# A change to a kernel

A Trainium2 kernel in raw Bass. Each change is traced through the code before it is run; then its result is given, and at the end why.

## The inputs

From the reference program:

~~~python
D_MODEL = 1024
BATCH = 1
SEQ = 2048
DEPTH = 1
RW_HEADS = 8
RW_HEAD_DIM = 64
RW_WIDTH = RW_HEADS * RW_HEAD_DIM
DECAY_LORA = 64
AAA_LORA = 64
GATE_LORA = 128
GN_EPS = 64e-5
NSA_HEADS = 8
NSA_KV_HEADS = 2
NSA_HEAD_DIM = 64
NSA_WIDTH = NSA_HEADS * NSA_HEAD_DIM
NSA_KV_WIDTH = NSA_KV_HEADS * NSA_HEAD_DIM
CMP_BLOCK = 32
CMP_STRIDE = 16
SEL_BLOCK = 64
N_SELECT = 8
WINDOW = 512
Q_BLOCK = 128
N_NSA_BRANCH = 3
FORCE_SCORE = 1e6
NEG_INF = -1e30
N_GROUPS = 4
EXPERTS_PER_GROUP = 8
N_EXPERTS = N_GROUPS * EXPERTS_PER_GROUP
TOP_K = 2
D_EXPERT = 512
ROW_BLOCK = 128
PLE_DIM = 256
NORM_EPS = 1e-6
RW_SIZES = (RW_WIDTH, RW_WIDTH, RW_WIDTH, DECAY_LORA, AAA_LORA, GATE_LORA)
REST_SIZES = (NSA_WIDTH, NSA_KV_WIDTH, NSA_KV_WIDTH, NSA_KV_WIDTH, NSA_KV_WIDTH,
              NSA_KV_WIDTH, NSA_KV_WIDTH, N_NSA_BRANCH * NSA_HEADS, D_MODEL, D_MODEL)
RW_IN = 3 * RW_WIDTH + DECAY_LORA + AAA_LORA + GATE_LORA
kernel_name = 'hybrid_rwkv7_nsa_hiermoe_block'
~~~

The reference program's inputs, by name, type and shape:

~~~text
x: float32 [1, 2048, 1024]
p: float32 [1, 1, 2048, 256]
g_mix: float32 [1, 1024]
w_in: float32 [1, 1024, 5144]
mu_shift: float32 [1, 1792]
rw_w0: float32 [1, 512]
rw_w2: float32 [1, 64, 512]
rw_a0: float32 [1, 512]
rw_a2: float32 [1, 64, 512]
rw_g2: float32 [1, 128, 512]
rw_k_k: float32 [1, 512]
rw_k_a: float32 [1, 512]
rw_r_k: float32 [1, 8, 64]
rw_ln_w: float32 [1, 512]
rw_ln_b: float32 [1, 512]
cmp_pos_k: float32 [1, 32, 64]
cmp_pos_v: float32 [1, 32, 64]
cmp_k_w1: float32 [1, 2048, 64]
cmp_k_w2: float32 [1, 64, 64]
cmp_v_w1: float32 [1, 2048, 64]
cmp_v_w2: float32 [1, 64, 64]
nsa_gate_b: float32 [1, 24]
w_up_rwkv: float32 [1, 512, 1024]
w_up_nsa: float32 [1, 512, 1024]
w_out: float32 [1, 1024, 1024]
g_ffn: float32 [1, 1024]
w_group: float32 [1, 1024, 4]
b_group: float32 [1, 4]
w_router: float32 [1, 1024, 32]
b_router: float32 [1, 32]
w_exp_gate_up: float32 [1, 32, 1024, 1024]
w_exp_down: float32 [1, 32, 512, 1024]
w_ple_proj: float32 [1, 256, 1024]
g_ple_norm: float32 [1, 1024]
g_ple_gate_in: float32 [1, 1024]
w_ple_gate: float32 [1, 1024, 1024]
g_final: float32 [1024]
~~~

## The kernel

This version passes the check below. Parts that the changes do not touch are left out, as marked.

~~~python
from contextlib import ExitStack
import math
import numpy as np
import concourse.bass as bass
from concourse import mybir
F32 = mybir.dt.float32
F32R = mybir.dt.float32r
I32 = mybir.dt.int32
ALU = mybir.AluOpType
ACT = mybir.ActivationFunctionType
AX = mybir.AxisListType
P = 128
D = 1024
S = 2048
DC = D // P
NT = S // P
NB = S // 512
HD = 64
# ... lines 19 to 23 left out
NSA_HEADS, KV_HEADS = 8, 2
Q_PER_KV = NSA_HEADS // KV_HEADS
# ... lines 26 to 30 left out
NEG = -1e30
# ... lines 32 to 42 left out
        self.eng, self.sem, self.base, self.n = eng, sem, 0, 0
# ... lines 44 to 49 left out
    def link(self, ins):
        self.mark(ins)
        self.wait()
    def loop(self, i, per):
        self.before, self.per = self.n, per
# ... lines 55 to 61 left out
    def sb(self, name, shape, dt=F32):
        return self.ctx.enter_context(self.nc.sbuf_tensor(f"{self.name}_{name}", shape, dt))
    def ps(self, name, shape, dt=F32):
        return self.ctx.enter_context(self.nc.psum_tensor(f"{self.name}_{name}", shape, dt))
    def sem(self, name):
        sem = self.ctx.enter_context(self.nc.semaphore(f"{self.name}_{name}"))
        self.numbers.append(sem.num)
        return sem
# ... lines 70 to 90 left out
def products(pe, dst, lhsT, rhs, start, stop):
    one = lambda a, b, first, last: pe.matmul(dst, a.bitcast(F32R), b.bitcast(F32R), start=first, stop=last)
    one(lhsT[0], rhs[0], start, False)
    one(lhsT[0], rhs[1], False, False)
    return one(lhsT[1], rhs[0], False, stop)
def cols(v, c):
    return v.rearrange("(c p) -> p c", c=c)
def build_identity(pool, ident, seen):
    pool.memset(ident[:, :], 0.0).then_inc(seen, 1)
    pool.wait_ge(seen, 1)
    pool.affine_select(out=ident[:, :], in_=ident[:, :], compare_op=ALU.not_equal, fill=1.0, base=0,
# ... lines 102 to 116 left out
class Fill:
    def __init__(self):
        self.jobs, self.tile_no, self.turn_no = [], {}, {}
        self.jobs += [("turn", 0, i) for i in range(2 * QCH)]
        for q in range(NQ):
            for j in range(N_COLS):
                self.jobs.append(("cols", q, j))
                i = j - N_RW - 14
                if q + 1 < NQ and 0 <= i < 2 * QCH:
                    self.jobs.append(("turn", q + 1, i))
        self.at = {job: n for n, job in enumerate(self.jobs)}
        for n, job in enumerate(self.jobs):
            table = self.turn_no if job[0] == "turn" else self.tile_no
            table[n] = len(table)
        self.first, steps = [], 0
        for kind, _, _ in self.jobs:
            self.first.append(steps)
            steps += 4 if kind == "turn" else 3 * DC
# ... lines 135 to 140 left out
        at = self.first[lead]
# ... lines 142 to 145 left out
        for upto, goal in ((SLOTS * (QCH - 1) - 4, self.first[self.at[("cols", 1, N_RW)]]),
# ... lines 147 to 149 left out
            n, begin, done = upto - done, at, upto
            for s in range(n):
                end = begin + (goal - begin) * (s + 1) // n
# ... lines 153 to 163 left out
def stage_front(nc, A, Z, x_t, early):
    H = RW_HEADS
    F = Fill()
    last_turn = [F.at[("turn", q, 2 * QCH - 1)] for q in range(NQ)]
# ... lines 168 to 170 left out
    with ExitStack() as ctx:
        st = Stage(nc, ctx, "fr")
# ... lines 173 to 263 left out
        def _(sync):
# ... lines 265 to 289 left out
            def ended(n, kind, q, j):
                if kind == "turn":
# ... lines 292 to 375 left out
        def _(pool):
# ... lines 377 to 384 left out
            keep_where(ident[:, :], [[-1, P]], 0, 1, ALU.not_equal, 1.0)
# ... lines 386 to 413 left out
            for at in (0, -B16):
                keep_where(sq[:, :, :].rearrange("p i (s d) -> p i s d", s=2), [[-B32, PAIRS], [-1, 2], [0, HD]], at, 1, ALU.not_equal, 1.0)
            for i in range(4):
                for s in range(2):
                    keep_where(low_rows[:, :], [[0, 1]], -(i * B32 + B16 + s), 1, ALU.not_equal, -1.0)
# ... lines 419 to 435 left out
        def _(pe):
            at = [0, 0]
            def step():
# ... lines 439 to 441 left out
                if at_step == 0:
# ... lines 443 to 449 left out
                    if kind == "turn":
# ... lines 451 to 457 left out
                if kind == "turn":
# ... lines 459 to 692 left out
        def _(act):
# ... lines 694 to 710 left out
            def ended(n, kind, q, j):
                act.wait_ge(filled, n + 1)
                if kind == "turn":
# ... lines 714 to 750 left out
            def decays(c):
# ... lines 752 to 754 left out
                for i in range(PAIRS):
                    ins = act.activation(sg[:, i, :], cb[:, 0, i * P:(i + 1) * P], ACT.Sigmoid, bias=par[:, W0, i:i + 1])
# ... lines 757 to 760 left out
                for i in range(PAIRS):
                    ins = act.activation(aa[:, i, :], cb[:, 1, i * P:(i + 1) * P], ACT.Sigmoid, bias=par[:, A0, i:i + 1])
# ... lines 763 to 772 left out
            def norm_roots(c, post):
# ... lines 774 to 779 left out
                if post >= 0:
                    ins = act.activation(nv[:, 1, :], cb[:, 1, CH:2 * CH], ACT.Sqrt, bias=eps[:, 0:1], scale=1.0 / HD)
# ... lines 782 to 870 left out
            act.activation(nv[:, 1, :], cb[:, 1, CH:2 * CH], ACT.Sqrt, bias=eps[:, 0:1], scale=1.0 / HD).then_inc(nv_ok, 1)
        @block.vector
        def _(dve):
# ... lines 874 to 892 left out
            def ended(n, kind, q, j):
                if kind == "turn":
# ... lines 895 to 1123 left out
                                             eb[own, 0, 0:PAIRS * HD].rearrange("p (i d) -> p i d", i=PAIRS), ALU.add))
                v.wait()
                dve.tensor_tensor(state[:, :, :], state[:, :, :], wide(dec[:, k, 1, :], HD), ALU.mult).then_inc(s_ok, 1)
                if more:
                    diagonal(nxt)
                for _ in range(5):
                    slot()
            for c in range(NCH):
                chunk(c)
            inverse_norms(NCH)
            scale_keys(NCH, NCH - 2)
            affine(NCH - 2)
            add_bonus(NCH - 2)
            gated(NCH - 2)
            center(NCH - 1)
            inverse_norms(NCH + 1)
            scale_keys(NCH + 1, NCH - 1)
            affine(NCH - 1)
            add_bonus(NCH - 1)
            gated(NCH - 1)
CMP_BLOCK, CMP_STRIDE, SEL_BLOCK, N_SELECT, WINDOW = 32, 16, 64, 8, 512
N_CMP = (S - CMP_BLOCK) // CMP_STRIDE + 1
N_SEL = S // SEL_BLOCK
HIGHEST = 3e38
WIN, SEL = 0, 1
RUN = 1024
class Plan:
    Y_RING, FRONTS_APART, TABLE_STEPS = 3, 7, 8
    def __init__(self):
        pairs = [(t, g) for t in reversed(range(NT)) for g in range(KV_HEADS)]
        ahead = 2
        self.units = [(t, g, WIN) for t, g in pairs[:ahead]]
        for n, (t, g) in enumerate(pairs):
            if n + ahead < len(pairs):
                self.units.append((*pairs[n + ahead], WIN))
            self.units.append((t, g, SEL))
        self.at = {unit: u for u, unit in enumerate(self.units)}
        self.first, self.block = [], []
        for u, (t, g, b) in enumerate(self.units):
            self.first.append(len(self.block))
            for kb in range(self.low(u), t + 1):
                self.block.append((u, kb))
        self.n = len(self.block)
        self.first.append(self.n)
        f = self.first
        self.small = self.at[WINDOW // P + 1, KV_HEADS - 1, SEL] + 1
        self.runs_at, self.run_end, self.begin, self.last = {}, [], [], []
        total = 0
        for u in range(len(self.units)):
            width = self.width(u)
            runs = [(h, at, min(RUN, width - at)) for at in range(0, width, RUN) for h in range(Q_PER_KV)]
            begin, end = self.place_of_runs(u)
            if u:
                begin = max(begin, self.last[u - 1])
            for i, (h, at, wide) in enumerate(runs):
                step = max(begin + i * max(end - begin, 1) // len(runs), self.taken(u, at, wide) - 1)
                self.runs_at.setdefault(step, []).append((total, u, h, at, wide, at + wide == width))
                if i == 0:
                    self.begin.append(step)
                total += 1
            self.last.append(step)
            self.run_end.append(total)
        self.out_step = [0] * len(pairs)
        later = self.n + 2 * self.FRONTS_APART
        for n in reversed(range(len(pairs))):
            t, g = pairs[n]
            u = self.at[t, g, SEL]
            later = min(self.begin[u] - (self.TABLE_STEPS if self.reused(u) else 4 if t else 2), later - self.FRONTS_APART)
            self.out_step[n] = later
        self.out_step[0] = max(self.out_step[0], 6)
        self.pe, self.act, self.dve, self.pool = {}, {}, {}, []
        put = lambda table, step, *what: table.setdefault(step, []).append(what)
        marks, pool = [], []
        for n, (t, g) in enumerate(pairs):
# ... lines 1198 to 1204 stand in the diff
        for u, (t, g, b) in enumerate(self.units):
            marks.append((f[u + 1] + 2, 3, u, "back", t, 2 * g + b))
        for t in range(NT):
            marks.append((f[self.at[t, 1, SEL] + 1] + 3, 4, NT - t, "turn_y", t, 0))
        self.pool = [what[3:] for what in sorted(pool)]
        self.misc = {}
        for step, _, _, kind, t, k in sorted(marks):
            if kind == "exps":
                put(self.act, step, kind, t, k)
                continue
            if kind == "inverse":
                put(self.dve, step, kind, t, k)
                continue
            self.misc[kind, t, k] = len(self.misc)
            put(self.pe, step, kind, t, k)
            put(self.act, step, kind, t, k)
            put(self.dve, step, kind, t, k)
        self.tail = 6
        for t, g in pairs:
            if t + self.Y_RING < NT:
                assert self.misc["turn_y", t + self.Y_RING, 0] < min(self.misc["out", t, g], self.misc["back", t, 2 * g + WIN])
    def low(self, u):
        t, _, b = self.units[u]
        return max(0, t - WINDOW // P) if b == WIN else 0
    def width(self, u):
        return (self.units[u][0] + 1 - self.low(u)) * P
    def home(self, u):
        t, _, b = self.units[u]
        if u >= self.small:
            return ((0, 0), (1, 2 * (WINDOW + P)), (1, WINDOW + P), (1, 0))[(u - self.small) % 4]
        return u % 2, RUN * (u // 2 % 2) if b == SEL and t < RUN // P else 0
    def taken(self, u, at, wide):
        side, column = self.home(u)
        need = 0
        for v in range(u):
            other, start = self.home(v)
            end = min(column + at + wide, start + self.width(v))
            if other == side and max(column + at, start) < end:
                need = max(need, self.first[v] + (end - start + P - 1) // P)
        return need
    def table_free(self, u):
        column, ends = self.home(u)[1], [0]
        for v in range(u):
            start = self.home(v)[1]
            if self.units[v][2] == SEL and max(column, start) < min(column + self.width(u), start + self.width(v)):
                ends.append(self.run_end[v])
        return max(ends)
    def reused(self, u):
        return 5 <= u < len(self.units) and self.units[u][2] == self.units[u - 2][2] == SEL and self.units[u][0] >= RUN // P
    def place_of_runs(self, u):
        f = self.first
        if u == 0:
            return -1, 0
        if u >= self.small + 2:
            return f[u - 2], f[u - 1]
        if u >= self.small:
            half = (f[self.small] + f[self.small - 1]) // 2
            return (f[u - 1], half) if u == self.small else (half, f[u - 1])
        if self.reused(u):
            return f[u - 2] + RUN // P - 1, f[u] - 2
        if self.reused(u + 1):
            return f[u - 1], min(f[u] - 2, f[u - 1] + RUN // P - 1)
        if u > self.at[RUN // P, KV_HEADS - 1, SEL]:
            return (f[u - 1], (2 * f[u] + f[u - 1]) // 3) if u % 2 == 0 else (self.last[u - 1] + 1, f[u] - 2)
        return f[u - 1], f[u] - 2
    def out_is_first(self, t, g):
        return self.misc["out", t, g] < self.misc["back", t, 2 * g + WIN]
def stage_nsa(nc, A, Z, shared, early):
    G, R = KV_HEADS, Q_PER_KV
    outer = ExitStack()
    with outer:
        kp = Stage(nc, outer, "at")
        k_hi, k_lo = (kp.sb(n, [P, 2, G, S]) for n in ("k_hi", "k_lo"))
# ... lines 1278 to 1283 left out
        F = Plan()
# ... lines 1285 to 1291 left out
        qf = take(QF * R * P).rearrange("p (k h t) -> p k h t", k=QF, h=R)
        t_cmp, keep_t, force_t = take(256), take(64), take(64)
        t_win, rows_ok = kp.sb("t_win", [P, WK]), kp.sb("rows_ok", [P, 1])
        overlap, pair = kp.sb("overlap", [P, N_SEL]), kp.sb("pair", [P, HD])
        q_raw = kp.sb("q_raw", [P, G, R, P])
        q_s = kp.sb("q_s", [P, 2, G, R, P])
        q_in, q_high, q_ok = (kp.lasting_sem(n, Z["whole"]) for n in ("q_in", "q_high", "q_ok"))
        qf_in = [kp.lasting_sem(f"qf_in{k}", Z["whole"]) for k in range(QF)]
        def q_rows(t, g):
            return Z["z"][ROW_Q + g * R * HD:ROW_Q + (g + 1) * R * HD, :].rearrange("(h d) s -> d h s", d=HD)[:, :, t * P:(t + 1) * P]
# ... lines 1302 to 1320 left out
        with ExitStack() as ctx:
# ... lines 1322 to 1328 left out
            hid = st.sb("hid", [HD, 2, G, N_CMP])
# ... lines 1330 to 1374 left out
            def _(pool):
# ... lines 1376 to 1386 left out
                masked(t_win[:, :], [[-1, WK]], WINDOW, 1, NEG)
                masked(t_win[:, :], [[1, WK]], -1, -1, NEG)
                step(pool.iota(t_cmp[:, :], [[CMP_STRIDE, 256]], base=-S, channel_multiplier=-1, allow_small_or_imprecise_dtypes=True))
                step(pool.tensor_scalar(t_cmp[:, :], t_cmp[:, :], 0.5 * (CMP_BLOCK - 1), 1.0, ALU.add, ALU.mult))
                masked(t_cmp[:, :], [[-CMP_STRIDE, 256]], S - (CMP_BLOCK - 1), 1, NEG)
# ... lines 1392 to 1400 left out
                step(pool.memset(overlap[:, :], 1.0))
                masked(overlap[:, :], [[-4, N_SEL]], 0, 1, 0.5)
                masked(overlap[:, :], [[-4, N_SEL]], 1, 1, 0.0)
                masked(overlap[:, :], [[4, N_SEL]], 2, -1, 0.5)
                masked(overlap[:, :], [[4, N_SEL]], 3, -1, 0.0)
                step(pool.memset(pair[:, :], 0.0))
                for d in range(2):
                    masked(pair[:, :], [[-1, HD]], -d * HD, 1, 1.0, ALU.not_equal)
# ... lines 1409 to 1411 left out
            def _(pe):
# ... lines 1413 to 1426 left out
                for a in range(2):
# ... lines 1428 to 1431 left out
                    both = acc[0:HD, a, 0:G * P].rearrange("p (g j) -> p g j", g=G)[:, :, 0:N_CMP]
                    pe.wait_ge(in_kv[a], 32)
                    for l in range(HALF):
                        ins = pe.matmul(both, w1[:, a, l, :], kv[:, a, :, l:l + CMP_STRIDE * (N_CMP - 1) + 1:CMP_STRIDE],
# ... lines 1436 to 1439 left out
                for g in range(G):
                    pe.matmul(out[:, 0:N_CMP], w2_k[:, g, :], hid[:, 0, g, :], start=(g == 0), stop=(g == G - 1))
                for g in range(G):
                    ins = pe.matmul(out[0:N_CMP, (2 + g) * P:(2 + g) * P + HD], hid[:, 1, g, :], w2_v[:, :],
                                    start=True, stop=True)
                ins.then_inc(out_made, 1)
                for n in range(4, 8):
                    turn_v(n)
                pe.wait_ge(in_g, 32)
                for t in range(NT):
                    ins = pe.transpose(gp[:, t * N_GATE:(t + 1) * N_GATE], g_raw[:, t * P:(t + 1) * P],
                                       ident[0:N_GATE, 0:N_GATE])
                ins.then_inc(g_made, 1)
            @block.scalar
            def _(act):
                def high(i):
                    br, g = i // G, i % G
                    act.wait_ge(in_k[i], 32)
                    act.copy(k_hi[:, br, g, :].bitcast(F32R), key_rows(i)).then_inc(k_high, 1)
                load_kv(act, 1)
                act.dma_start(w2_v[:, :], A["cmp_v_w2"][0]).then_inc(in_w, 16)
                act.wait_ge(w2_clear, 1)
                for g in range(G):
                    act.dma_start(w2_k[:, g, g * HD:(g + 1) * HD], A["cmp_k_w2"][0]).then_inc(in_w, 16)
                act.wait_ge(pos_made, 2)
                for a in range(2):
                    act.copy(pos_p[:, a:a + 1], out[0:HD, POS + a:POS + a + 1]).then_inc(pos_ok, 1)
                def hidden(a):
                    act.wait_ge(hid_made, a + 1)
                    act.wait_ge(pos_ok, a + 1)
                    for g in range(G):
                        act.activation(hid[:, a, g, :], acc[0:HD, a, g * P:g * P + N_CMP], ACT.Gelu_apprx_tanh,
                                       bias=pos_p[:, a:a + 1]).then_inc(hid_ok, 1)
                def values(n):
                    act.wait_ge(turned, n + 1)
                    act.copy(v2[:, n // 4, n % 4 * 4:n % 4 * 4 + 4, :, 0:HD].bitcast(F32R),
                             tp[:, n % 4, :].rearrange("p (t g d) -> p t g d", t=4, g=G)).then_inc(v_high, 1)
                hidden(0)
                for n in range(4):
                    values(n)
                high(0)
                high(1)
                hidden(1)
                for n in range(4, 8):
                    values(n)
                high(2)
                high(3)
                act.wait_ge(g_ok, 1)
                act.activation(gates[:, :, :], gates[:, :, :], ACT.Sigmoid).then_inc(g_done, 1)
                act.wait_ge(g_done, 1)
            @block.vector
            def _(dve):
                def low(i):
                    br, g = i // G, i % G
                    dve.wait_ge(k_high, i + 1)
                    dve.tensor_tensor(k_lo[:, br, g, :].bitcast(F32R), key_rows(i), k_hi[:, br, g, :], ALU.subtract).then_inc(k_ok, 1)
                def value_rests(n):
                    dve.wait_ge(v_high, n + 1)
                    at = (slice(None), n // 4, slice(n % 4 * 4, n % 4 * 4 + 4), slice(None))
                    dve.tensor_tensor(v2[at + (slice(HD, P),)].bitcast(F32R), tp[:, n % 4, :].rearrange("p (t g d) -> p t g d", t=4, g=G),
                                      v2[at + (slice(0, HD),)], ALU.subtract).then_inc(v_ok, 1)
                for n in range(4):
                    value_rests(n)
                low(0)
                low(1)
                dve.wait_ge(out_made, 1)
                dve.tensor_copy(kcmp[:, 0:N_CMP], out[:, 0:N_CMP]).then_inc(out_ok, 1)
                for g in range(G):
                    dve.tensor_copy(vcmp[0:N_CMP, g, :], out[0:N_CMP, (2 + g) * P:(2 + g) * P + HD]).then_inc(out_ok, 1)
                for n in range(4, 8):
                    value_rests(n)
                dve.wait_ge(g_made, 1)
                dve.tensor_tensor(gates[:, :, :], gp[:, :].rearrange("p (t n) -> p t n", t=NT),
                                  gate_b[:, :].rearrange("p (o n) -> p o n", o=1).to_broadcast([P, NT, N_GATE]),
                                  ALU.add).then_inc(g_ok, 1)
                low(2)
                low(3)
                dve.wait_ge(out_ok, 3)
        with ExitStack() as ctx:
            st = Stage(nc, ctx, "aq")
            pc, pct = st.sb("pc", [P, R, P]), st.sb("pct", [P, R, P])
            cst = st.sb("cst", [P, 3, R])
            imp, imp2 = st.sb("imp", [P, N_SEL]), st.sb("imp2", [P, N_SEL])
            SELS = 6
            sel = st.sb("sel", [P, SELS, N_SEL])
            top = st.sb("top", [P, 8])
            tg = st.sb("tg", [P, S])
            sc_even, sc_odd = st.sb("sc_even", [P, R, WK]), st.sb("sc_odd", [P, R, S])
            UR = 8
            least, total = st.sb("least", [P, UR, 2, R]), st.sb("total", [P, UR, R])
            weight = st.sb("weight", [P, R])
            PT = 3
            p_hi, p_lo = st.sb("p_hi", [P, PT, R, P]), st.sb("p_lo", [P, PT, R, P])
            oT = st.sb("oT", [P, R, P])
            y, yT = st.sb("y", [P, Y, G, R, HD]), st.sb("yT", [P, NSA_W // P, P])
            s_bank, t_bank = st.ps("s_bank", [P, 2, RUN]), st.ps("t_bank", [P, 2, 512])
            o_bank, misc = st.ps("o_bank", [P, 512]), st.ps("misc", [P, 512])
            tabs = st.sem("tabs")
            s_made, s_read, exp_ok, turned, hi_ok, lo_ok, pv_made, ot_ok = (
                st.sem(n) for n in ("s_made", "s_read", "exp_ok", "turned", "hi_ok", "lo_ok", "pv_made", "ot_ok"))
# ... lines 1540 to 1545 stand in the diff
            STEPS = range(-F.lead, F.n + F.tail)
            order = lambda t: NT - 1 - t
            front_no = lambda t, g: G * order(t) + g
            def sc_of(u):
                side, column = F.home(u)
                return (sc_even, sc_odd)[side][:, :, column:column + F.width(u)]
            @block.sync
            def _(sync):
                load_raw(sync, 2)
                for o in range(QF, NT):
                    sync.wait_ge(misc_made, F.misc["scores", NT - 1 - o + QF, G - 1] + 1)
                    load_qf(sync, o)
                    load_raw(sync, o)
            @block.gpsimd
            def _(pool):
                n = [0]
                def step(ins):
                    ins.then_inc(tabs, 1)
                    n[0] += 1
                    pool.wait_ge(tabs, n[0])
                def masked(t, pattern, base, cm, fill, op=ALU.is_ge):
                    step(pool.affine_select(out=t, in_=t, compare_op=op, fill=fill, base=base,
                                            pattern=pattern, channel_multiplier=cm))
                def take_q(t):
                    pool.wait_ge(s_made, F.run_end[F.at[t + 2, G - 1, SEL]])
                    split_q(pool, order(t))
                def normalise(t, g):
                    f = front_no(t, g)
                    pool.wait_ge(inv_ok, f + 1)
# ... lines 1575 to 1580 stand in the diff
                    pool.wait_ge(sel_ok, f + 1)
                    u = F.at[t, g, SEL]
                    column = F.home(u)[1]
                    if F.table_free(u):
                        pool.wait_ge(s_read, F.table_free(u))
                    pool.tensor_tensor(tg[:, column:column + keys].rearrange("p (n b) -> p n b", n=blocks),
                                       t_sel[:, S - t * P:S - t * P + keys].rearrange("p (n b) -> p n b", n=blocks),
                                       sel[:, f % SELS, 0:blocks].rearrange("p (n o) -> p n o", o=1).to_broadcast([P, blocks, SEL_BLOCK]),
                                       ALU.add).then_inc(tg_ok, 1)
                w = S + P
                step(pool.iota(t_sel[:, :], [[1, w]], base=-S, channel_multiplier=-1, allow_small_or_imprecise_dtypes=True))
                masked(t_sel[:, :], [[-1, w]], S, 1, NEG)
# ... lines 1593 to 1598 stand in the diff
                        take_q(t)
            @block.tensor
            def _(pe):
                def misc_free(n):
                    pe.wait_ge(misc_read, n)
                def event(kind, t, k):
                    n = F.misc[kind, t, k]
                    if kind == "scores":
                        own = slice(k * HD, (k + 1) * HD)
                        pe.wait_ge(qf_in[order(t) % QF], 32 * (order(t) // QF + 1))
                        misc_free(n)
                        for h in range(R):
                            ins = pe.matmul(misc[:, h * P:h * P + N_CMP], qf[own, order(t) % QF, h, :], kcmp[own, 0:N_CMP], start=True, stop=True)
                    if kind == "turn":
                        pe.wait_ge(pc_ok, front_no(t, k) + 1)
                        misc_free(n)
                        for h in range(R):
# ... lines 1616 to 1624 stand in the diff
                        pe.wait_ge(ot_ok, F.at[t, k // 2, k % 2] + 1)
                        misc_free(n)
                        for h in range(R):
                            ins = pe.matmul(misc[:, h * HD:(h + 1) * HD], oT[:, h, :], pair[:, :], start=True, stop=True)
                    if kind == "turn_y":
                        pe.wait_ge(y_ok, F.at[t, G - 1, SEL] + 1)
                        misc_free(n)
                        for c in range(NSA_W // P):
                            ins = pe.transpose(misc[:, c * P:(c + 1) * P], y[:, t % Y, c // 2, 2 * (c % 2):2 * (c % 2) + 2, :]
                                               .rearrange("p h d -> p (h d)"), ident[:, :])
                    ins.then_inc(misc_made, 1)
                def turn(n):
                    u, kb = F.block[n]
                    if n == F.first[u]:
                        pe.wait_ge(exp_ok, R * (u + 1))
                    if n >= 2:
                        pe.wait_ge(lo_ok, n - 1)
                    at = (kb - F.low(u)) * P
                    for h in range(R):
                        ins = pe.transpose(t_bank[:, n % 2, h * P:(h + 1) * P], sc_of(u)[:, h, at:at + P], ident[:, :])
                    ins.then_inc(turned, 1)
                def score(i, u, h, at, wide):
                    t, g, b = F.units[u]
                    pe.wait_ge(q_ok, order(t) + 1)
                    if i >= 2:
                        pe.wait_ge(s_read, i - 1)
                    key = F.low(u) * P + at
                    for c in range(0, wide, 512):
                        size = min(512, wide - c)
                        dst = s_bank[:, i % 2, c:c + size]
                        for n, k in enumerate((k_hi, k_lo)):
                            ins = pe.matmul(dst, q_s[:, t % 2, g, h, :].bitcast(F32R),
                                            k[:, b, g, key + c:key + c + size].bitcast(F32R), start=n == 0, stop=n == 1)
                    ins.then_inc(s_made, 1)
                def weigh(n):
                    u, kb = F.block[n]
                    t, g, b = F.units[u]
                    first, last = n == F.first[u], n + 1 == F.first[u + 1]
                    pe.wait_ge(lo_ok, n + 1)
                    if first and u:
                        pe.wait_ge(ot_ok, u)
                    for p in (p_hi, p_lo):
                        ins = pe.matmul(o_bank[:, :], v2[:, b, kb, g, :].bitcast(F32R), flat(p[:, n % PT, :, :]).bitcast(F32R),
                                        start=first and p is p_hi, stop=last and p is p_lo)
                    ins.then_inc(pv_made, 1)
                for n in STEPS:
                    if 0 <= n < F.n:
                        turn(n)
                    if 0 <= n - 2 < F.n:
                        weigh(n - 2)
                    for what in F.pe.get(n, ()):
                        event(*what)
                    for i, u, h, at, wide, last in F.runs_at.get(n, ()):
                        score(i, u, h, at, wide)
            @block.scalar
            def _(act):
                def event(kind, t, k):
                    f = front_no(t, k)
                    n = F.misc.get((kind, t, k))
                    if kind == "exps":
                        act.wait_ge(misc_read, F.misc["scores", t, k] + 1)
                        for h in range(R):
                            ins = act.activation(pc[:, h, 0:N_CMP], pc[:, h, 0:N_CMP], ACT.Exp, scale=-1.0,
                                                 bias=cst[:, 0, h:h + 1], accum_out=cst[:, 1, h:h + 1])
                        ins.then_inc(cexp_ok, 1)
                    if kind == "turn":
                        act.wait_ge(misc_made, n + 1)
                        act.copy(flat(pct[0:N_CMP, :, :]), misc[0:N_CMP, :]).then_inc(misc_read, 1)
                    if kind == "out" and F.out_is_first(t, k):
                        act.wait_ge(misc_made, n + 1)
                        act.wait_ge(imp_ok, f + 1)
                        for h in range(R):
                            c = 3 * (k * R + h)
                            ins = act.activation(y[:, t % Y, k, h, :], misc[:, h * HD:(h + 1) * HD], ACT.Copy, scale=gates[:, t, c:c + 1])
                        ins.then_inc(misc_read, 1)
                    if kind == "turn_y":
                        act.wait_ge(misc_made, n + 1)
                        if order(t):
                            act.wait_ge(y_out, 16 * order(t))
                        act.copy(flat(yT[:, :, :]), misc[:, :]).then_inc(misc_read, 1)
                        act.wait_ge(misc_read, n + 1)
                        act.dma_start(Z["yn"].rearrange("(c p) s -> p c s", p=P)[:, :, t * P:(t + 1) * P],
                                      yT[:, :, :]).then_inc(y_out, 16)
                def exp(i, u, h, at, wide):
                    act.wait_ge(s_read, i + 1)
                    sc, size = sc_of(u), at + wide
                    act.activation(sc[:, h, 0:size], sc[:, h, 0:size], ACT.Exp, scale=-1.0,
                                   bias=least[:, u % UR, 1 if at else 0, h:h + 1], accum_out=total[:, u % UR, h:h + 1]).then_inc(exp_ok, 1)
                def take_out(n, u):
                    act.wait_ge(pv_made, n - 1)
                    if u:
                        t, g, b = F.units[u - 1]
                        act.wait_ge(misc_made, F.misc["back", t, 2 * g + b] + 1)
                    act.copy(flat(oT[:, :, :]), o_bank[:, :]).then_inc(ot_ok, 1)
                for n in STEPS:
                    ended = F.block[n - 2][0] if 0 <= n - 2 < F.n and n - 1 == F.first[F.block[n - 2][0] + 1] else None
                    early = ended is not None and n > F.first[ended] + 2
                    done = [run for run in F.runs_at.get(n - 1, ()) if run[5]]
                    for i, u, h, at, wide, last in done:
                        if F.first[u] == n:
                            exp(i, u, h, at, wide)
                    if 0 <= n < F.n:
                        act.wait_ge(turned, n + 1)
                        if n >= PT:
                            act.wait_ge(pv_made, n - PT + 1)
                        act.copy(flat(p_hi[:, n % PT, :, :]).bitcast(F32R), t_bank[:, n % 2, :]).then_inc(hi_ok, 1)
                    if early:
                        take_out(n, ended)
                    for i, u, h, at, wide, last in done:
                        if F.first[u] != n:
                            exp(i, u, h, at, wide)
                    for what in F.act.get(n, ()):
                        event(*what)
                    if ended is not None and not early:
                        take_out(n, ended)
                act.wait_ge(y_out, NT * 16)
            @block.vector
            def _(dve):
                v = Chain(dve, vec)
                def compressed_scores(n, t, g):
                    dve.wait_ge(misc_made, n + 1)
                    for h in range(R):
                        ins = dve.tensor_tensor_reduce(
                            out=pc[:, h, 0:N_CMP], in0=misc[:, h * P:h * P + N_CMP],
                            in1=t_cmp[:, P - t * (P // CMP_STRIDE):P - t * (P // CMP_STRIDE) + N_CMP],
                            scale=-SLOPES[g * R + h], scalar=HIGHEST, op0=ALU.add, op1=ALU.min, accum_out=cst[:, 0, h:h + 1])
                    ins.then_inc(misc_read, 1)
                def inverse(t, g):
                    dve.wait_ge(cexp_ok, front_no(t, g) + 1)
                    ins = dve.reciprocal(cst[:, 2, :], cst[:, 1, :])
                    if t == 0:
                        v.link(ins)
                        ins = dve.tensor_scalar(cst[:, 2, :], cst[:, 2, :], rows_ok[:, 0:1], None, ALU.mult)
                    ins.then_inc(inv_ok, 1)
                def add_scaled(t, g, scale_of):
                    for h in range(R):
                        ins = dve.scalar_tensor_tensor(out=y[:, t % Y, g, h, :], in0=misc[:, h * HD:(h + 1) * HD], scalar=scale_of(h),
                                                       in1=y[:, t % Y, g, h, :], op0=ALU.mult, op1=ALU.add)
                    return ins
                def select(n, t, g):
                    f = front_no(t, g)
                    at = slice(32 - 2 * t, 32 - 2 * t + N_SEL)
                    dve.wait_ge(misc_made, n + 1)
                    dve.tensor_tensor(imp[:, :], misc[:, R * HD:R * HD + N_SEL], keep_t[:, at], ALU.mult).then_inc(imp_ok, 1)
                    dve.wait_ge(imp_ok, f + 1)
                    if not F.out_is_first(t, g):
                        v.link(add_scaled(t, g, lambda h: gates[:, t, 3 * (g * R + h):3 * (g * R + h) + 1]))
                        dve.sem_inc(misc_read, 1)
                    v.link(dve.tensor_tensor(imp[:, :], imp[:, :], force_t[:, at], ALU.add))
                    v.link(dve.memset(imp[:, 0:1], FORCE))
                    v.link(dve.max(top[:, :], imp[:, :]))
                    v.link(dve.match_replace(imp2[:, :], top[:, :], imp[:, :], HIGHEST))
                    if f >= SELS:
                        dve.wait_ge(tg_ok, f - SELS + 1)
                    dve.tensor_scalar(sel[:, f % SELS, :], imp2[:, :], HIGHEST, NEG, ALU.not_equal, ALU.mult).then_inc(sel_ok, 1)
                def combine(n, t, j):
                    g, b = j // 2, j % 2
                    u = F.at[t, g, b]
                    gate = gates[:, t, 3 * R * g:3 * R * (g + 1)].rearrange("p (h b) -> p b h", b=3)[:, 1 if b == SEL else 2, :]
                    dve.wait_ge(exp_ok, R * (u + 1))
                    v.link(dve.reciprocal(weight[:, :], total[:, u % UR, :]))
                    v.link(dve.tensor_tensor(weight[:, :], weight[:, :], gate, ALU.mult))
                    dve.wait_ge(misc_made, n + 1)
                    if b == WIN and not F.out_is_first(t, g):
                        ins = dve.tensor_tensor(y[:, t % Y, g, :, :], misc[:, 0:R * HD].rearrange("p (h d) -> p h d", h=R),
                                                weight[:, :].rearrange("p (h o) -> p h o", o=1).to_broadcast([P, R, HD]), ALU.mult)
                    else:
                        if F.out_is_first(t, g):
                            dve.wait_ge(misc_read, F.misc["out", t, g] + 1)
                        ins = add_scaled(t, g, lambda h: weight[:, h:h + 1])
                    ins.then_inc(y_ok, 1)
                    dve.wait_ge(y_ok, u + 1)
                    dve.sem_inc(misc_read, 1)
                def event(kind, t, k):
                    n = F.misc.get((kind, t, k))
                    if kind == "scores":
                        compressed_scores(n, t, k)
                    if kind == "inverse":
                        inverse(t, k)
                    if kind == "out":
                        select(n, t, k)
                    if kind == "back":
                        combine(n, t, k)
                def mask(i, u, h, at, wide):
                    t, g, b = F.units[u]
                    dve.wait_ge(s_made, i + 1)
                    if b == SEL:
                        dve.wait_ge(tg_ok, front_no(t, g) + 1)
                        column = F.home(u)[1] + at
                        table = tg[:, column:column + wide]
                    else:
                        table = t_win[:, WK - wide:WK]
                    if F.taken(u, at, wide):
                        dve.wait_ge(turned, F.taken(u, at, wide))
                    slot = least[:, u % UR, 1 if at else 0, h:h + 1]
                    if at:
                        dve.wait_ge(s_read, i - R + 1)
                    dve.tensor_tensor_reduce(out=sc_of(u)[:, h, at:at + wide], in0=s_bank[:, i % 2, 0:wide], in1=table,
                                             scale=-SLOPES[g * R + h], scalar=least[:, u % UR, 0, h:h + 1] if at else HIGHEST,
                                             op0=ALU.add, op1=ALU.min, accum_out=slot).then_inc(s_read, 1)
                for n in STEPS:
                    if 0 <= n < F.n:
                        dve.wait_ge(hi_ok, n + 1)
                        dve.tensor_tensor(flat(p_lo[:, n % PT, :, :]).bitcast(F32R), t_bank[:, n % 2, :], flat(p_hi[:, n % PT, :, :]),
                                          ALU.subtract).then_inc(lo_ok, 1)
                    for what in F.dve.get(n, ()):
                        event(*what)
                    for i, u, h, at, wide, last in F.runs_at.get(n, ()):
                        mask(i, u, h, at, wide)
N_GROUPS, PER_GROUP = 4, 8
N_EXPERTS = N_GROUPS * PER_GROUP
D_EXPERT = 512
MAX_BLOCKS = 2 * S // P + N_EXPERTS
N_LOGITS = N_GROUPS + N_EXPERTS
FINAL = N_EXPERTS + 2
def stage_mix(nc, A, Z, keep):
    lg = keep["lg"]
    with ExitStack() as ctx:
        st = Stage(nc, ctx, "mx")
        YC = RW_W // P
        TW = 256
        TB = TW // P
        N_BLOCKS = S // TW
        LAST = N_BLOCKS - 1
        up, up_h = (st.sb(n, [P, 2, YC, D]) for n in ("up", "up_h"))
        wo, wo_h = (st.sb(n, [P, DC, D]) for n in ("wo", "wo_h"))
        ys, ys_h = (st.sb(n, [P, 2, YC, TW]) for n in ("ys", "ys_h"))
        mg = st.sb("mg", [P, 2, DC, TW])
        res = st.sb("res", [P, TB, D])
        part = st.sb("part", [P, 2, TW])
        w_raw = st.sb("w_raw", [P, D])
# ... lines 1856 to 1955 left out
        def _(pe):
# ... lines 1957 to 1982 left out
            def turn(m, half):
# ... lines 1984 to 1995 left out
            for b in range(N_BLOCKS):
                for d in range(DC):
                    mix(b, d)
                    if b:
                        first, second = tile(b - 1, 0), tile(b - 1, 1)
                        if d == 0:
                            turn(first, 1)
                        if d == 1:
                            logits(first)
                        if d == 3:
                            turn(second, 0)
                        if d == 5:
                            turn(second, 1)
# ... lines 2009 to 2014 left out
                turn(tile(b, 0), 0)
            first, second = tile(LAST, 0), tile(LAST, 1)
            turn(first, 1)
            logits(first)
            turn(second, 0)
            turn(second, 1)
# ... lines 2021 to 2154 left out
def stage_route(nc, A, Z, keep, wx):
# ... lines 2156 to 2158 left out
    with ExitStack() as ctx:
        st = Stage(nc, ctx, "rt")
        E3 = [P, N_EXPERTS, NT]
        small = lambda n: st.sb(n, [P, NT, 1])
        gmax, gsum, g_at, m1, m2, at, ratio, total = (small(n) for n in ("gmax", "gsum", "g_at", "m1", "m2", "at", "ratio", "total"))
        gd, g_one, le, cand, tmp = (st.sb(n, [P, NT, PER_GROUP]) for n in ("gd", "g_one", "le", "cand", "tmp"))
        one = [st.sb(f"one{n}", [P, NT, PER_GROUP]) for n in range(2)]
# ... lines 2166 to 2236 left out
        def _(dve):
# ... lines 2238 to 2242 left out
            def first_max(values, n, top, out):
                v.link(dve.tensor_reduce(top, values, AX.X, ALU.max))
                v.link(dve.tensor_tensor(cand[:, :, 0:n], values, wide(top, n), ALU.is_ge))
# ... lines 2246 to 2259 left out
            first_max(le[:, :, :], PER_GROUP, m1[:, :, :], one[0][:, :, :])
            v.link(dve.scalar_tensor_tensor(out=le[:, :, :], in0=one[0][:, :, :], scalar=NEG, in1=le[:, :, :],
                                            op0=ALU.mult, op1=ALU.add))
            first_max(le[:, :, :], PER_GROUP, m2[:, :, :], one[1][:, :, :])
# ... lines 2264 to 2275 left out
            for n in range(2):
                for g in range(N_GROUPS):
                    ins = dve.tensor_tensor(by_tile(hot[n][:, g * PER_GROUP:(g + 1) * PER_GROUP, :]), one[n][:, :, :],
# ... lines 2279 to 2326 left out
def stage_experts(nc, A, Z, keep, wx, last):
    ends = keep["ends"]
    with ExitStack() as ctx:
        st = Stage(nc, ctx, "ex")
# ... lines 2331 to 2357 left out
        def experts(eng, one):
            with eng.Fori(0, N_EXPERTS // 2 - 1) as i:
                one(i, 0, (i, 1))
                one(i, 1, (i + 1, 0))
            i = N_EXPERTS // 2 - 1
            one(i, 0, (i, 1))
            one(i, 1, None)
# ... lines 2365 to 2427 left out
        def _(pe):
# ... lines 2429 to 2448 left out
            def expert(i, k, after):
                e = 2 * i + k
                def one(b, is_last):
# ... lines 2452 to 2467 left out
                blocks(pe, e, one)
# ... lines 2469 to 2473 left out
        def _(act):
# ... lines 2475 to 2487 left out
            def expert(i, k, after):
                def one(b, is_last):
# ... lines 2490 to 2505 left out
                blocks(act, 2 * i + k, one)
# ... lines 2507 to 2516 left out
        def _(dve):
# ... lines 2518 to 2529 left out
            def expert(i, k, after):
                def one(b, is_last):
# ... lines 2532 to 2546 left out
                blocks(dve, 2 * i + k, one)
# ... lines 2548 to 2561 left out
        st = Stage(nc, ctx, "mo")
# ... lines 2563 to 2580 left out
        st = Stage(nc, ctx, "fi")
# ... lines 2582 to 2883 left out
~~~

## The check

Each version is built for the chip and then run in the instruction-level simulator with its race detector on. The run must end, and the outputs must be finite and agree with the reference within bounds. A version can fail by a data race, a semaphore race, a deadlock, NaN or inf, wrong values, a read of memory that it has not written, or a refusal by the build. The simulator fills memory that was never written with NaN and refuses most reads of bytes that still belong to an earlier tile.

## Change 1, to the kernel above

~~~diff
--- before.py
+++ after.py
@@ -1198,7 +1198,7 @@
             out = self.out_step[n]
             marks += [(out - 10, 0, n, "scores", t, g), (out - 4, 1, n, "turn", t, g), (out, 2, n, "out", t, g)]
             marks += [(out - 9, 0.3, n, "exps", t, g), (out - 7, 0.6, n, "inverse", t, g)]
-            pool += [(out - 6, 0, n, "normalise", t, g), (self.begin[self.at[t, g, SEL]] - 2, 1, n, "bias", t, g)]
+            pool += [(out - 6, 0, n, "normalise", t, g), (out - 3, 0.5, n, "add_heads", t, g), (self.begin[self.at[t, g, SEL]] - 2, 1, n, "bias", t, g)]
             if g == 0 and t + 2 < NT:
                 pool.append((self.last[self.at[t + 2, 1, SEL]] + 1, 2, n, "take_q", t, 0))
         self.lead = -min(m[0] for m in marks)
@@ -1540,6 +1540,7 @@
             misc_made, misc_read, cexp_ok, inv_ok, pc_ok, imp_ok, sel_ok, tg_ok, y_ok, vec = (
                 st.sem(n) for n in ("misc_made", "misc_read", "cexp_ok", "inv_ok", "pc_ok", "imp_ok", "sel_ok",
                                     "tg_ok", "y_ok", "vec"))
+            halved, added = st.sem("halved"), st.sem("added")
             y_out = st.lasting_sem("y_out", Z["whole"])
             block = st.block()
             flat = lambda a: a.rearrange("p h t -> p (h t)")
@@ -1575,6 +1576,13 @@
                     pool.tensor_tensor(pc[:, :, 0:N_CMP], pc[:, :, 0:N_CMP],
                                        cst[:, 2, :].rearrange("p (h o) -> p h o", o=1).to_broadcast([P, R, N_CMP]),
                                        ALU.mult).then_inc(pc_ok, 1)
+                def add_heads(t, g):
+                    f = front_no(t, g)
+                    two, one = pc[0:N_CMP, 0:2, :], pc[0:N_CMP, 0, :]
+                    pool.wait_ge(misc_read, F.misc["turn", t, g] + 1)
+                    pool.tensor_tensor(two, pct[0:N_CMP, 0:2, :], pct[0:N_CMP, 2:4, :], ALU.add).then_inc(halved, 1)
+                    pool.wait_ge(halved, f + 1)
+                    pool.tensor_tensor(one, pc[0:N_CMP, 0, :], pc[0:N_CMP, 1, :], ALU.add).then_inc(added, 1)
                 def bias(t, g):
                     f, keys = front_no(t, g), (t + 1) * P
                     blocks = keys // SEL_BLOCK
@@ -1593,6 +1601,8 @@
                 for kind, t, g in F.pool:
                     if kind == "normalise":
                         normalise(t, g)
+                    if kind == "add_heads":
+                        add_heads(t, g)
                     if kind == "bias":
                         bias(t, g)
                     if kind == "take_q":
@@ -1616,9 +1626,8 @@
                             ins = pe.transpose(misc[0:N_CMP, h * P:(h + 1) * P], pc[:, h, 0:N_CMP], ident[:, :])
                     if kind == "out":
                         misc_free(n)
-                        for h in range(R):
-                            pe.matmul(misc[:, R * HD:R * HD + N_SEL], pct[0:N_CMP, h, :], overlap[0:N_CMP, :],
-                                      start=h == 0, stop=h == R - 1)
+                        pe.wait_ge(added, front_no(t, k) + 1)
+                        pe.matmul(misc[:, R * HD:R * HD + N_SEL], pc[0:N_CMP, 0, :], overlap[0:N_CMP, :], start=True, stop=True)
                         for h in range(R):
                             ins = pe.matmul(misc[:, h * HD:(h + 1) * HD], pct[0:N_CMP, h, :], vcmp[0:N_CMP, k, :], start=True, stop=True)
                     if kind == "back":
~~~

### Trace

1. The hunks, in the diff's order.
   - Plan: adds the pool entry `(out - 3, 0.5, n, "add_heads", t, g)`, one per front, 32 in all.
   - Semaphores: adds `halved` and `added`.
   - `add_heads`: GpSimd waits on `misc_read`, reads `pct[0:127, 0:4, :]`, writes `pc[0:127, 0:2, :]`, then adds `pc` heads 0 and 1 into head 0. It increments `halved` and `added`.
   - Dispatch: calls `add_heads` from the pool list.
   - PE "out": waits on `added`. One matmul with `pc[0:N_CMP, 0, :]` as stationary operand replaces four with `pct`, into `misc[:, 256:288]`.

2. Shapes and legality. N_CMP = (2048 - 32)/16 + 1 = 127. `pct` is [128, 4, 128], indexed block, head, query. The sum over heads is (h0+h2)+(h1+h3), which by linearity of the matmul replaces the old accumulation. Both `pct[0:N_CMP, 0:2, :]` and `pct[0:N_CMP, 2:4, :]` are [127, 2, 128]. All GpSimd operands are SBUF tiles, none in PSUM, and start at partition 0. The matmul has 127 contraction rows in both operands and 128 output partitions, and it writes 32 fp32 columns of one bank with `start=True`. The four `vcmp` matmuls use columns 0 to 255, each with its own start, and nothing later accumulates onto them. That closes.

3. Are the bytes of `pct` present? ACT does `act.copy(flat(pct[0:N_CMP, :, :]), misc[0:N_CMP, :]).then_inc(misc_read, 1)` for "turn", and `add_heads` waits for `F.misc["turn", t, g] + 1`. All 128 columns of each head come from PE transposes of 128 query rows, so column 127 is written. The next overwrite of `pct` follows the next "turn" on PE, which is behind this front's "out" on PE, which waits on `added`. Both sides close.

4. Inside `add_heads`: the second add reads partitions the first wrote. `pool.wait_ge(halved, f + 1)` stands between them. Fronts go through the list in increasing n, so `halved` and `added` are f+1 after front f. No other instruction increments them. Both counts close.

5. Did the transposes finish reading `pc` before the first add writes it? ACT's copy waits `misc_made` of "turn", which rides on the last transpose, and the Trainium skill states that matmuls complete in program order. `misc_read` then releases GpSimd. Closed for the same front.

6. Can the new wait close a cycle? PE at step out needs `added`, from a pool entry at out - 3. Earlier pool entries are "normalise", "bias" and "take_q", and the "add_heads" of earlier fronts.
   - "take_q" waits on `s_made` for runs ending at step `last`, and is itself placed at last + 1, so PE has issued those runs before step out.
   - "bias" at begin - 2 waits on `sel_ok` of an "out" at begin - 2 or earlier, and on `s_read` of earlier units, whose runs are at begin at the latest. If it precedes `add_heads` of another front m, then begin - 2 <= out_m - 3, so those runs precede step out_m.
   - "normalise" at out - 6 was already required for "turn" at out - 4.
   
   No cycle is found.

7. Who else writes `pc` while it holds the sum? DVE's `compressed_scores` for the next front writes `out=pc[:, h, 0:N_CMP]` for four heads, after only `dve.wait_ge(misc_made, n + 1)`. ACT's "exps" then rewrites the same elements in place. Formerly `pc` was dead after "turn"; now it must live until "out". The question is whether scores of front n+1 can lie before "out" of front n.

8. The plan gives scores at out - 10, turn at out - 4, out at out, while `FRONTS_APART` is 7. Where the spacing is exactly 7, scores(n+1) falls at out_n + 7 - 10 = out_n - 3. That is after turn(n) and before out(n). Does such spacing occur?

9. The last pairs, by hand. Let N be `self.n`. There are 64 units; the last four are (0,1,WIN), (1,1,SEL), (0,0,SEL), (0,1,SEL), with 1, 2, 1 and 1 blocks. So f[63] = N-1, f[62] = N-2, f[61] = N-4, f[60] = N-5. `place_of_runs` gives u=63 a start of f[61] = N-4 and u=62 a start of f[60] = N-5; `max` with `last` or `taken(...) - 1` can only raise these, and neither goes beyond N. So begin[63] <= N and begin[62] >= N-5.
   - Pair 31: `later` starts at N + 14. For t = 0 not reused, out_31 = min(begin[63] - 2, N + 7) = begin[63] - 2.
   - Pair 30: min(begin[62] - 2, out_31 - 7). Since begin[63] - begin[62] <= 5, the second is smaller, so out_30 = out_31 - 7.
   
   Hence scores(31) is at out_30 - 3, turn(30) at out_30 - 4, out(30) at out_30. The `misc` numbers follow that order.

10. Trace of that place. ACT's copy for turn(30) raises `misc_read` to T+1, where T is its number. This releases GpSimd into `add_heads(0,0)`. The scores(31) event on PE has a number S > T; `misc_free(S)` needs `misc_read` >= S, and nothing in it names `halved` or `added`. PE writes `misc`, raises `misc_made`, and DVE writes `pc[:, 0..3, 0:127]`. GpSimd is meanwhile writing `pc[0:127, 0:2, :]` and reading and writing head 0 again. The bytes are the same, in different instructions on DVE and GpSimd, and no wait orders one against the other.

11. Does the later PE wait repair it? PE "out"(30) waits `misc_free`, so DVE's scores are written by then, and waits `added`. That orders both before the read but not against each other. "exps"(31) at out_30 - 2 on ACT waits only on `misc_read` for scores(31), so its in-place write of `pc` is also unordered with the adds. "normalise"(31), at out_31 - 6 = out_30 + 1, follows `add_heads` on the same queue, but that is too late to protect anything.

12. Data effect. If DVE writes after the sum, the importance matmul uses front 31's values in place of the sum; if the adds land last, front 31's heads 0 and 1 are corrupted. Either order gives one front bad numbers, so the conflict is not benign. On fronts spaced by 10 or more, scores(n+1) would lie at out_n or later; these are safe when "out" precedes it.

13. Weighing. Shapes, legality, counts and progress close. The decisive fault is the lifetime of `pc`: DVE `compressed_scores` and ACT "exps" of the next front against GpSimd `add_heads` and the PE read. The missing order exists on every schedule for the final pair of fronts, so the race detector should report it before wrong values are compared at the end. The forecast is a data race on `pc`.

Verdict before the run: it fails with a data race (chance of passing: 3 in 100).

### Result

The version failed with a data race.

~~~text
RaceCondition: Single-core race (core 0)
WRITE(aq_pc) without proper synchronization with prior op WRITE(aq_pc) which is Pool instruction #577, but this WRITE is only synchronized with Pool instructions through #576.
Prior Instruction I-17189 :  PL TensorTensor wait:S[aq_misc_read]>=2 out=[dt.float32@aq_pc_set:[[512, 127], [1, 256]]] in=[dt.float32@aq_pct_set:[[512, 127], [1, 256]], dt.float32@aq_pct_set+256:[[512, 127], [1, 256]]] op=AluOpType.add  update:S[aq_halved]++1
Current Instruction I-26138 : DVE TENSOR_TENSOR_REDUCE_ADD_MIN wait:S[aq_misc_made]>=3 out=[dt.float32@aq_pc_set:[[512, 128], [1, 127]], dt.float32@aq_cst_set:[[12, 128], [1, 1]]] in=[dt.float32@aq_misc_set:[[512, 128], [1, 127]], dt.float32@sh_shared_set+3720:[[4096, 128], [1, 127]], 300000000000000000000000000000000000000, -0.03125] isa_opcode=174 verify=True op_name=TENSOR_TENSOR_REDUCE_ADD_MIN rd1_en=True subdim=0 shape=CustomDveShape.TTSS imm2=0.0 row=1 perf_max=0 stateful=False 
~~~

## Trying a fix

Steps 7 and 10 found it: Pool I-17189 (#577, `misc_read` >= 2) is the first add, DVE I-26138 (`misc_made` >= 3) the next scores write, already at the first two fronts. The sum needs bytes outside `pc`; `bias` never reads `t_sel[:, 0:128]`.

~~~diff
--- before.py
+++ after.py
@@ -1579,9 +1579,11 @@
                 def add_heads(t, g):
                     f = front_no(t, g)
-                    two, one = pc[0:N_CMP, 0:2, :], pc[0:N_CMP, 0, :]
+                    one = t_sel[0:N_CMP, 0:P]
                     pool.wait_ge(misc_read, F.misc["turn", t, g] + 1)
-                    pool.tensor_tensor(two, pct[0:N_CMP, 0:2, :], pct[0:N_CMP, 2:4, :], ALU.add).then_inc(halved, 1)
-                    pool.wait_ge(halved, f + 1)
-                    pool.tensor_tensor(one, pc[0:N_CMP, 0, :], pc[0:N_CMP, 1, :], ALU.add).then_inc(added, 1)
+                    pool.tensor_tensor(one, pct[0:N_CMP, 0, :], pct[0:N_CMP, 1, :], ALU.add).then_inc(halved, 1)
+                    pool.wait_ge(halved, 2 * f + 1)
+                    pool.tensor_tensor(one, one, pct[0:N_CMP, 2, :], ALU.add).then_inc(halved, 1)
+                    pool.wait_ge(halved, 2 * f + 2)
+                    pool.tensor_tensor(one, one, pct[0:N_CMP, 3, :], ALU.add).then_inc(added, 1)
                 def bias(t, g):
                     f, keys = front_no(t, g), (t + 1) * P
@@ -1628,5 +1630,5 @@
                         misc_free(n)
                         pe.wait_ge(added, front_no(t, k) + 1)
-                        pe.matmul(misc[:, R * HD:R * HD + N_SEL], pc[0:N_CMP, 0, :], overlap[0:N_CMP, :], start=True, stop=True)
+                        pe.matmul(misc[:, R * HD:R * HD + N_SEL], t_sel[0:N_CMP, 0:P], overlap[0:N_CMP, :], start=True, stop=True)
                         for h in range(R):
                             ins = pe.matmul(misc[:, h * HD:(h + 1) * HD], pct[0:N_CMP, h, :], vcmp[0:N_CMP, k, :], start=True, stop=True)
~~~

`pc` is dead after "turn" again. `bias` starts at `S - t * P`, at least 128, so the sum overlaps no table read and needs no new space. The next front's first add waits for its "turn" copy, behind this front's "out" on PE. Three adds raise `halved` twice per front. The remaining risks are an unseen use of those columns in left-out lines and rounding that moves a selection; both seem small. Chance of passing: 88 in 100.

The patched version passed the check.

The run confirms that the race is gone and values stay within bounds; the patched version was not run on a chip. The patch cures the fault and keeps one importance matmul, also removing the "exps" exposure. It gives up the paired-head add: three dependent adds with two waits replace two adds with one. The forecast admits that left-out lines could use those `t_sel` columns. No hunk was tested alone.

## Why change 1 failed

The rule is the code's semaphore chain: a wait orders only what leads to the increments it counts. Before the change the transposes of "turn" were the last users of a front's `pc`, and PE order with `misc_made` put them before DVE's write.

A chip is exposed too: the Trainium skill's architecture page says engines run in parallel and that unsynced access to the same memory is a real hazard. How often values would be damaged was not run.

The trace in hindsight. The forecast of a data race on `pc` was right. Steps 7 and 8 decided it, with the DVE writer and the offset that falls between turn and out. Steps 9 and 10 hold for fronts 30 and 31, the last instance; the result settles that the pattern also holds at the first pair. Step 11 named a second exposure, "exps" against the adds; the message does not show it, and the patched version lacks it because neither the adds nor the "out" matmul touches `pc`.

To carry over. When a change reuses a buffer as scratch after its former last reader, find the next iteration's first writer in the pipelined schedule and check that its wait chain includes the new accesses. Here the next front's scores can be issued before the current front's "out".
